# A change to a kernel

A Trainium2 kernel in Tile. Each change is traced through the code before it is run; then its result is given, and at the end why.

## The inputs

From the reference program:

~~~python
D_MODEL = 1024
BATCH = 1
SEQ = 512
DEPTH = 2
GRID_W = 64
CTX_LEN = 256
N_BRANCH = 4
MIX_W = D_MODEL // 2
HEAD_DIM = 64
S5_GROUP_CH = 16
S5_GROUPS = MIX_W // S5_GROUP_CH
S5_STATE = 64
S5_DT_MIN = 1e-3
S5_DT_MAX = 1e-1
CONV_W = 3
NA_HEADS = MIX_W // HEAD_DIM
NA_ROWS = 8
NA_COLS = 16
GQA_Q_HEADS = MIX_W // HEAD_DIM
GQA_KV_HEADS = 2
GQA_KV_W = GQA_KV_HEADS * HEAD_DIM
ATTN_BLOCK = 128
WINDOW = 128
ROPE_BASE = 10000.0
ROPE_PAIRS = HEAD_DIM // 4
EPS = 1e-6
NEG_INF = -1e30
BRANCH_NAMES = ("s5", "conv", "na", "gqa")
PROJ_LAYOUT = (
    ("s5_u", MIX_W), ("s5_gate", MIX_W),
    ("conv_v", MIX_W), ("conv_b", MIX_W), ("conv_c", MIX_W), ("conv_gate", MIX_W),
    ("na_q", MIX_W), ("na_k", MIX_W), ("na_v", MIX_W), ("na_gate", MIX_W),
    ("gqa_q", MIX_W), ("gqa_k", GQA_KV_W), ("gqa_v", GQA_KV_W), ("gqa_gate", MIX_W),
    ("merge_s5", D_MODEL), ("merge_conv", D_MODEL), ("merge_na", D_MODEL), ("merge_gqa", D_MODEL),
)
~~~

The reference program's inputs, by name, type and shape:

~~~text
x: float32 [1, 512, 1024]
c: float32 [1, 1024]
ctx: float32 [1, 256, 1024]
c_ctx: float32 [1024]
norm_g: float32 [2, 1024]
w_ada: float32 [2, 1024, 3072]
b_ada: float32 [2, 3072]
w_in: float32 [2, 1024, 10496]
s5_a_re: float32 [2, 2, 32, 64]
s5_a_im: float32 [2, 2, 32, 64]
s5_log_dt: float32 [2, 2, 32]
s5_b_re: float32 [2, 2, 32, 64, 16]
s5_b_im: float32 [2, 2, 32, 64, 16]
s5_c_re: float32 [2, 2, 32, 16, 64]
s5_c_im: float32 [2, 2, 32, 16, 64]
s5_d: float32 [2, 32, 16]
s5_w_glu: float32 [2, 512, 512]
conv_w: float32 [2, 3, 512]
conv_b: float32 [2, 512]
na_q_g: float32 [2, 64]
na_k_g: float32 [2, 64]
na_rel_bias: float32 [2, 8, 15, 31]
gqa_q_g: float32 [2, 64]
gqa_k_g: float32 [2, 64]
gqa_sink: float32 [2, 8]
w_br: float32 [2, 4, 512, 1024]
w_out: float32 [2, 1024, 1024]
~~~

## The kernel

This version passes the check below. Parts that the changes do not touch are left out, as marked.

~~~python
import math
from contextlib import ExitStack
import numpy as np
import concourse.bacc as bacc
import concourse.bass as bass
import concourse.tile as tile
from concourse import mybir
from concourse.bass_utils import run_bass_kernel_spmd
F32 = mybir.dt.float32
F32R = mybir.dt.float32r
AF = mybir.ActivationFunctionType
OP = mybir.AluOpType
PSUM = bass.MemoryType.PSUM
L = 2
D = 1024
SEQ = 512
CTX = 256
TOK = CTX + SEQ
NEG = -1e30
EPS = 1e-6
KD = D // 128
U_BR, U_OUT, U_GLU, N_UNITS = 82, 98, 106, 108
S5_U, S5_GATE, CV_V, CV_B, CV_C, CV_GATE = 0, 4, 8, 12, 16, 20
NA_Q, NA_K, NA_V, NA_GATE, GQ_Q, GQ_K, GQ_V, GQ_GATE, MERGE = 24, 28, 32, 36, 40, 44, 45, 46, 50
C_BADA, C_G, C_CONVB, C_CONVW, C_NAQ, C_NAK, C_GQQ, C_GQK, C_SINK, N_COLS = 0, 24, 32, 36, 48, 49, 50, 51, 52, 60
B_S5, B_CONV, B_NA, B_GQA = 0, 1, 2, 3
NA_KEYS = [(0, 2), (0, 3), (1, 4), (2, 4)]
Q = 8
NCH = TOK // Q
CC = CTX // Q
SG = 4
TWO_PI_4 = [1.5703125, 0.00048375129699707031, 7.5495336018e-08]
def layouts(x, c, ctx, c_ctx, norm_g, w_ada, b_ada, w_in, s5_a_re, s5_a_im, s5_log_dt,
# ... lines 34 to 37 left out
    xc = np.concatenate([ctx[0], x[0]], axis=0)
# ... lines 39 to 41 left out
    cols = np.zeros((L, 128, N_COLS), f)
# ... lines 43 to 46 left out
    for n, g in ((C_NAQ, na_q_g), (C_NAK, na_k_g), (C_GQQ, gqa_q_g), (C_GQK, gqa_k_g)):
        cols[:, :, n] = np.tile(g, (1, 2))
# ... lines 49 to 52 left out
    br = w_br.reshape(L, 4, 4, 128, 8, 128).transpose(0, 1, 4, 3, 2, 5)
    wu[:, 82:98] = br.reshape(L, 16, 2, 128, 4, 128).transpose(0, 1, 3, 2, 4, 5).reshape(L, 16, 128, 8, 128)
    wu[:, 98:106] = w_out.reshape(L, KD, 128, 8, 128).transpose(0, 3, 2, 1, 4)
    gl = s5_w_glu.reshape(L, 4, 128, 4, 128).transpose(0, 3, 2, 1, 4)
    wu[:, 106:108] = gl.reshape(L, 2, 2, 128, 4, 128).transpose(0, 1, 3, 2, 4, 5).reshape(L, 2, 128, 8, 128)
    a["wu"] = wu.reshape(L, N_UNITS, 128, D)
    sp = np.empty((L, 128, 3, 2, 32), f)
    for n, p in enumerate((s5_a_re, s5_a_im)):
        sp[:, :, n] = np.tile(p.transpose(0, 3, 1, 2), (1, 2, 1, 1))
# ... lines 62 to 73 left out
    r, cl = np.divmod(np.arange(128), 16)
    bias = np.full((L, 8, 4, 128, 384), NEG, f)
    for j, (k0, k1) in enumerate(NA_KEYS):
        qr, qc = r, j * 16 + cl
        kr = np.concatenate([r for _ in range(k0, k1)])
        kc = np.concatenate([b * 16 + cl for b in range(k0, k1)])
# ... lines 80 to 100 left out
    cos, sin = np.cos(ang).astype(f).T, np.sin(ang).astype(f).T
    k[:, 1285:1797] = np.tile(cos, (4, 1))
    k[:, 1797:2309] = np.concatenate([-sin, sin, -sin, sin], axis=0)
    a["kc"] = k
    return a
class Net:
    def __init__(self, tc, nc, ap, ctx, dbg):
        self.tc, self.nc, self.ap, self.dbg = tc, nc, ap, dbg
# ... lines 109 to 125 stand in the diff
    def t3(self, pool, name, tag=None, bufs=None, dt=F32):
        return pool.tile([128, TOK], dt, name=name, tag=tag or name, bufs=bufs)
    def unit(self, l, i):
        nc, p = self.nc, self.perm
        with self.tc.high_priority():
            raw = p.tile([128, D], F32, name="wraw", bufs=2)
            nc.sync.dma_start(raw, self.ap["wu"][l, i])
            hi = p.tile([128, D], F32R, name="whi", bufs=2)
            lo = p.tile([128, D], F32R, name="wlo", bufs=2)
            nc.scalar.copy(hi, raw)
            self.lo_eng.tensor_tensor(lo, raw, hi.bitcast(F32), op=OP.subtract)
        return hi, lo
# ... lines 138 to 141 left out
    def dense(self, w, k0, nk, xh, xl, parts):
        nc = self.nc
        out = {}
        for q in parts:
            s = slice(CTX, TOK) if q == "l" else slice(0, CTX)
            o = self.ps.tile([128, 512], F32, name="p" + q, bufs=2 if q == "l" else 1)
            out[q] = o[:, :s.stop - s.start]
            n = 0
            for k in range(nk):
                c = slice((k0 + k) * 128, (k0 + k + 1) * 128)
                for a, b in ((w[0], xh), (w[0], xl), (w[1], xh)):
                    nc.tensor.matmul(out[q], a[:, c], b[k][:, s], start=n == 0, stop=n == 3 * nk - 1)
                    n += 1
        return out
    def proj(self, l, i, parts):
        return self.dense(self.unit(l, i), 0, KD, self.hh, self.hl, parts)
    @staticmethod
    def span(parts):
        return slice(0 if "c" in parts else CTX, TOK if "l" in parts else CTX)
    @staticmethod
    def sl(q):
        return slice(CTX, TOK) if q == "l" else slice(0, CTX)
# ... lines 164 to 171 stand in the diff
            nc.sync.dma_start(cv, self.ap["cv"].rearrange("a b -> () a b").to_broadcast([128, 2, D]))
            nc.scalar.activation(sc, cv, AF.Tanh, scale=0.5)
            nc.vector.scalar_tensor_tensor(sc.rearrange("p a b -> p (a b)"), sc.rearrange("p a b -> p (a b)"), 1.0,
                                           cv.rearrange("p a b -> p (a b)"), op0=OP.add, op1=OP.mult)
            nc.vector.tensor_scalar(sc, sc, 0.5, None, op0=OP.mult)
        self.siluc = sc
    def adaln(self, l, pool, blocks, vecs):
        nc = self.nc
        if l not in self.mod:
            self.mod[l] = self.perm.tile([128, 24, 2], F32, name=f"mod{l}")
        m = self.mod[l]
        for b in blocks:
            w = pool.tile([128, D], F32, name="wada", bufs=2)
            nc.sync.dma_start(w, self.ap["wada"][l, b])
            for v in vecs:
                j = pool.tile([128, D], F32, name="wadaj", bufs=1)
                nc.vector.scalar_tensor_tensor(j, w, 1.0, self.siluc[:, v], op0=OP.mult, op1=OP.mult,
                                               accum_out=m[:, b, v:v + 1])
        s = slice(blocks[0], blocks[-1] + 1)
        badd = self.cols[:, l, C_BADA + s.start:C_BADA + s.stop]
        for v in vecs:
            nc.vector.tensor_tensor(m[:, s, v], m[:, s, v], badd, op=OP.add)
            if s.start == 8:
                nc.vector.scalar_tensor_tensor(m[:, s, v], m[:, s, v], 1.0, self.cols[:, l, C_G:C_G + 8],
                                               op0=OP.add, op1=OP.mult)
            if s.start == 16:
                nc.vector.tensor_scalar(m[:, s, v], m[:, s, v], 0.25, None, op0=OP.mult)
    def norm(self, l, pool, xs, q):
        nc = self.nc
        n = self.sl(q).stop - self.sl(q).start
        nb = n // 128
        v = 0 if q == "l" else 1
        sums = self.ps.tile([128, 512], F32, name="M")
        for k in range(KD):
            sq = pool.tile([128, 512], F32, name="nsq", bufs=2)[:, :n]
            nc.scalar.activation(sq, xs[k], AF.Square)
            if k == 0:
                keep = []
            keep.append(sq)
            for b in range(nb):
                nc.tensor.matmul(sums[:, b * 8 + k:b * 8 + k + 1], sq[:, b * 128:(b + 1) * 128], self.ones[:, 0:1],
                                 start=True, stop=True)
        t = pool.tile([128, 8], F32, name="ntiny", bufs=4)
        nc.vector.tensor_reduce(t[:, :nb], sums[:, :8 * nb].rearrange("p (b k) -> p b k", k=8),
                                axis=mybir.AxisListType.X, op=OP.add)
        nc.vector.tensor_scalar(t[:, :nb], t[:, :nb], 1.0 / D, EPS, op0=OP.mult, op1=OP.add)
        r = pool.tile([128, 8], F32, name="ntiny", bufs=4)
        nc.gpsimd.tensor_tensor(r[:, :nb], t[:, :nb], self.mhalf.to_broadcast([128, nb]), op=OP.pow)
        rb = self.ps.tile([128, 512], F32, name="T", bufs=2)
        for b in range(nb):
            nc.tensor.transpose(rb[:, b * 128:(b + 1) * 128], r[:, b:b + 1].to_broadcast([128, 128]), self.ident)
        rs = pool.tile([128, 512], F32, name="nrs", bufs=1)[:, :n]
        nc.scalar.copy(rs, rb[:, :n])
        m = self.mod[l]
        s = self.sl(q)
        for k in range(KD):
            h = pool.tile([128, 512], F32, name="nh", bufs=3)[:, :n]
            nc.gpsimd.tensor_tensor(h, xs[k], rs, op=OP.mult)
            nc.vector.tensor_scalar(h, h, m[:, 8 + k, v:v + 1], m[:, k, v:v + 1], op0=OP.mult, op1=OP.add)
            self.split(self.hh[k][:, s], self.hl[k][:, s], h)
    def new_h(self):
# ... lines 233 to 243 stand in the diff
        if scale == 1.0:
# ... lines 245 to 281 stand in the diff
            d = dst[:, self.sl(q)]
            if q == "l" and na:
                nc.scalar.copy(d.rearrange("p (b r c) -> p r b c", b=4, r=8),
                               z[q].rearrange("p (r b c) -> p r b c", r=8, b=4))
            else:
                nc.scalar.copy(d, z[q])
    def qk_unit(self, l, pool, blk, gain, parts, na, scale, stacks):
        nc = self.nc
        sp = self.span(parts)
        b0 = sp.start // 128
        nb = 6 - b0
        z = self.proj(l, blk, parts)
        raw = self.t3(pool, "qraw", tag="qt", bufs=5)
        self.evac(raw, z, parts, na)
        sq = self.t3(pool, "qsq", tag="qt", bufs=5)
        nc.gpsimd.tensor_tensor(sq[:, sp], raw[:, sp], raw[:, sp], op=OP.mult)
        sums = self.ps.tile([128, 512], F32, name="M")
        for b in range(nb):
            c = (b0 + b) * 128
            nc.tensor.matmul(sums[:, 2 * b:2 * b + 2], sq[:, c:c + 128], self.blk1, start=True, stop=True)
        t = pool.tile([128, 12], F32, name="qtiny", bufs=4)
        s2 = 1.0 / (scale * scale)
        nc.vector.tensor_scalar(t[:, :2 * nb], sums[:, :2 * nb], s2 / 64, EPS * s2, op0=OP.mult, op1=OP.add)
        r = pool.tile([128, 12], F32, name="qtiny", bufs=4)
        nc.gpsimd.tensor_tensor(r[:, :2 * nb], t[:, :2 * nb], self.mhalf.to_broadcast([128, 2 * nb]), op=OP.pow)
        rw = self.t3(pool, "qrw", tag="qt", bufs=5)
        nc.gpsimd.tensor_copy(rw[:, :nb * 128].rearrange("p (b c) -> p b c", c=64),
                              r[:, :2 * nb][:, :, None].to_broadcast([128, 2 * nb, 64]))
        n = self.t3(pool, "qn", tag="qt", bufs=5)
        g = self.cols[:, l, gain:gain + 1]
        for q in parts:
            s = self.sl(q)
            rb = self.ps.tile([128, 512], F32, name="T", bufs=2)
            for b in range(s.start // 128, s.stop // 128):
                nc.tensor.transpose(rb[:, b * 128 - s.start:b * 128 - s.start + 128],
                                    rw[:, (b - b0) * 128:(b - b0 + 1) * 128], self.ident)
            nc.vector.scalar_tensor_tensor(n[:, s], raw[:, s], g, rb[:, :s.stop - s.start], op0=OP.mult, op1=OP.mult)
        if not na:
            sw = self.t3(pool, "qsw", tag="qt", bufs=5)
            s = self.sl("l")
            for a, b in ((0, 32), (32, 0), (64, 96), (96, 64)):
                nc.sync.dma_start(sw[a:a + 32, s], n[b:b + 32, s])
            nc.gpsimd.tensor_tensor(n[:, s], n[:, s], self.cos, op=OP.mult)
            nc.gpsimd.tensor_tensor(sw[:, s], sw[:, s], self.sin, op=OP.mult)
            nc.vector.tensor_tensor(n[:, s], n[:, s], sw[:, s], op=OP.add)
        hi, lo = self.t3(pool, "qhi", bufs=1, dt=F32R), self.t3(pool, "qlo", bufs=1, dt=F32R)
        self.split(hi[:, sp], lo[:, sp], n[:, sp])
        for dst, part, src, h in stacks:
            s = (hi if src == "h" else lo)[h * 64:(h + 1) * 64, sp]
            nc.sync.dma_start(dst[part * 64:(part + 1) * 64, sp].bitcast(F32), s.bitcast(F32))
    def k_stacks(self, pool):
        kh = [self.t3(pool, f"kh{h}", bufs=1, dt=F32R) for h in range(2)]
        kl = [self.t3(pool, f"kl{h}", bufs=1, dt=F32R) for h in range(2)]
        return kh, kl, [(d[h], a, s, h) for d, s in ((kh, "h"), (kl, "l")) for h in range(2) for a in range(2)]
    def q_stacks(self, pool):
        qs = [self.t3(pool, f"qs{h}", bufs=1, dt=F32R) for h in range(2)]
        return qs, [(qs[h], a, s, h) for h in range(2) for a, s in ((0, "h"), (1, "l"))]
    def v_unit(self, l, pool, blk, na):
        nc = self.nc
        z = self.proj(l, blk, "cl")
        raw = self.t3(pool, "vraw", tag="qt", bufs=5)
        self.evac(raw, z, "cl", na)
        vh = pool.tile([128, 6, 128], F32R, name="vh", bufs=1)
        vl = pool.tile([128, 6, 128], F32R, name="vl", bufs=1)
        for b0, b1 in ((0, 2), (2, 6)):
            o = self.ps.tile([128, 512], F32, name="T", bufs=2)
            for b in range(b0, b1):
                nc.tensor.transpose(o[:, (b - b0) * 128:(b - b0 + 1) * 128], raw[:, b * 128:(b + 1) * 128], self.ident)
            n = (b1 - b0) * 128
            self.split(vh[:, b0:b1].rearrange("p b c -> p (b c)"), vl[:, b0:b1].rearrange("p b c -> p (b c)"), o[:, :n])
        return vh, vl
    def attend(self, pool, qs, kh, kl, vh, vl, vc, qtok, k0, k1, bias, sink, dst):
        nc = self.nc
        n = (k1 - k0) * 128
        S = self.ps.tile([128, 1024], F32, name="S")
        qa = qs[:, qtok:qtok + 128]
        for i, k in enumerate((kh, kl)):
            if n:
                nc.tensor.matmul(S[:, 512 - n:512], qa, k[:, CTX + k0 * 128:CTX + k1 * 128], start=i == 0, stop=i == 1)
        for i, k in enumerate((kh, kl)):
            nc.tensor.matmul(S[:, 512:768], qa, k[:, :CTX], start=i == 0, stop=i == 1)
# ... lines 363 to 379 left out
        nb = (k1 - k0) + 2
        for b0 in range(0, nb, 4):
            b1 = min(nb, b0 + 4)
            T = self.ps.tile([128, 512], F32, name="T", bufs=2)
            for b in range(b0, b1):
                nc.tensor.transpose(T[:, (b - b0) * 128:(b - b0 + 1) * 128], s[:, a + b * 128:a + (b + 1) * 128], self.ident)
            c = slice(b0 * 128, b1 * 128)
            self.split(ph[:, c], pl[:, c], T[:, :(b1 - b0) * 128])
        o = self.ps.tile([128, 512], F32, name="M")
        i = 0
        for b in range(nb):
            vb = 2 + k0 + b if b < k1 - k0 else b - (k1 - k0)
            c = slice(b * 128, (b + 1) * 128)
            for v, p in ((vh, ph), (vh, pl), (vl, ph)):
                nc.tensor.matmul(o[:64, :128], v[:, vb, vc:vc + 64], p[:, c], start=i == 0, stop=i == 3 * nb - 1)
                i += 1
        dst(o[:64, :128])
    def store_y(self, y, h, j, na):
        nc = self.nc
        part = y[h * 64:(h + 1) * 64]
        def f(o):
            if j < 0:
                nc.scalar.copy(part[:, (j + 2) * 128:(j + 3) * 128], o)
            elif na:
                nc.scalar.copy(part[:, CTX:].rearrange("p (r b c) -> p b r c", r=8, b=4)[:, j],
                               o.rearrange("p (r c) -> p r c", c=16))
# ... lines 406 to 465 stand in the diff
        n = 2 * ng
        raw = pool.tile([128, 3, 2, ng], F32, name="sraw", bufs=1)
        for d in range(2):
            nc.sync.dma_start(raw[:, :, d], self.ap["s5p"][l][:, :, d, g0:g0 + ng])
        flat = lambda i: raw[:, i].rearrange("p d g -> p (d g)")
        are, aim, ldt = flat(0), flat(1), flat(2)
        cnt = [0]
        def T(k=1, keep=None):
# ... lines 474 to 512 left out
        sq = tt(ts(aq, -1.0, 2.0, OP.mult, OP.add), q, OP.mult, out=T(keep="sq"))
        sn = tt(tt(s0, cq, OP.mult), tt(c0, sq, OP.mult), OP.add, out=T(keep="sn"))
        cs = tt(tt(c0, cq, OP.mult), tt(s0, sq, OP.mult), OP.subtract, out=T(keep="cs"))
        P = {}
# ... lines 517 to 519 left out
        tt(mag, cs, OP.mult, out=pr[:, 1])
        tt(mag, sn, OP.mult, out=pi[:, 1])
# ... lines 522 to 566 left out
        for t_ in (bi_, ai_):
            f = t_.rearrange("p a b -> p (a b)")
            V.tensor_scalar(f, f, self.sigma, None, op0=OP.mult)
        rho = mag
# ... lines 571 to 587 stand in the diff
        ng = P["ng"]
        c0 = g0 - P["g0"]
        m, gm = divmod(g0, 8)
        W = SG * NCH
        T3 = lambda: self.t3(pool, "s5", tag="s5", bufs=self.ns5)
        u = T3()
        uf = u[:, :W].rearrange("p (g c) -> p g c", g=SG)
        ub = u[:, W:].rearrange("p (g c) -> p g c", g=SG)
        for g in range(SG):
# ... lines 597 to 600 left out
        mt = pool.tile([128, 4, 2, SG, 16], F32, name="smt", bufs=1)
# ... lines 602 to 638 left out
            o = self.ps.tile([128, 512], F32, name="T", bufs=2)
# ... lines 640 to 646 left out
            o = self.ps.tile([128, 512], F32, name="T", bufs=2)
# ... lines 648 to 659 left out
        C, S = T3(), T3()
        t1 = T3()
        v4 = lambda t: t.rearrange("p (e a b) -> p e a b", e=2 * SG, a=12)
        for d in range(2):
            cs = slice(d * ng + c0, d * ng + c0 + SG)
            half = lambda t: v4(t)[:, d * SG:(d + 1) * SG]
            A = lambda t: t[:, 0:12, cs].rearrange("p a e -> p e a")[:, :, :, None].to_broadcast([128, SG, 12, 8])
# ... lines 667 to 680 left out
            o = self.ps.tile([128, 512], F32, name="T", bufs=2)
# ... lines 682 to 684 left out
        xs = T3()
# ... lines 686 to 688 left out
        G.tensor_tensor(xs, xs, S, op=OP.mult)
        V.tensor_tensor(x, x, xs, op=OP.add)
        gt = T3()
        V.tensor_tensor_scan(gt, R, x, 0.0, op0=OP.mult, op1=OP.add)
# ... lines 693 to 695 left out
        V.tensor_tensor(gt, gt, C, op=OP.mult)
        G.tensor_tensor(gs, gs, S, op=OP.mult)
# ... lines 698 to 704 left out
        V.tensor_tensor(hv[:, 1, :, CC:], av[:, 1, :, CC - 1:NCH - 1][:, :, ::-1], bv[:, 1, :, CC - 1:NCH - 1][:, :, ::-1],
                        op=OP.subtract)
        a = CC if l == L - 1 else 0
        o = self.ps.tile([128, 512], F32, name="T", bufs=2)
        for g in range(SG):
            og = o[:, g * NCH + a:(g + 1) * NCH]
            nc.tensor.matmul(og, TT[:, g], uf[:, g, a:], start=True, stop=False)
            nc.tensor.matmul(og, WO[:, 0, g, 1:9].rearrange("p k i -> p (k i)"), hv[:, 0, g, a:], start=False, stop=False)
            nc.tensor.matmul(og, WO[:, 1, g, 0:8].rearrange("p k i -> p (k i)"), hv[:, 1, g, a:], start=False, stop=True)
        yo = T3()
# ... lines 715 to 733 stand in the diff
                yv = y.rearrange("p (t c) -> p t c", t=Q)
                for g in range(8):
                    nc.sync.dma_start(yv[g * 16:(g + 1) * 16, :, a:],
                                      yd[m, :, g].rearrange("(t o) c -> o t c", o=16)[:, :, a:])
                q = self.t3(pool, "s5", tag="s5", bufs=self.ns5)
                qv = q.rearrange("p (t c) -> p t c", t=Q)
# ... lines 740 to 753 stand in the diff
        for i in range(2):
            w = self.unit(l, U_GLU + i)
# ... lines 756 to 791 stand in the diff
        sp = self.span(parts)
        ah = [self.t3(pool, f"ah{k}", dt=F32R) for k in range(KD)]
        al = [self.t3(pool, f"al{k}", dt=F32R) for k in range(KD)]
        for k in range(KD):
            self.split(ah[k][:, sp], al[k][:, sp], acc[k][:, sp])
        for m in range(8):
            x = xnew(m)
            nc.sync.dma_start(x[:, sp], xold(m)[:, sp])
            z = self.dense(self.unit(l, U_OUT + m), 0, KD, ah, al, parts)
            for q in parts:
                nc.vector.scalar_tensor_tensor(x[:, self.sl(q)], z[q], self.mod[l][:, 16 + m, (0 if q == "l" else 1):(1 if q == "l" else 2)],
                                               x[:, self.sl(q)], op0=OP.mult, op1=OP.add)
def body(tc, nc, ap, dbg=()):
    with ExitStack() as ctx:
        net = Net(tc, nc, ap, ctx, dbg)
# ... lines 807 to 839 stand in the diff
                if l < L - 1:
                    for m in range(8):
                        nc.sync.dma_start(xd[m], xn[m])
                        net.dump(f"x{l}{m}", xn[m])
                    with tc.tile_pool(name=f"nm_{l}", bufs=1) as p:
                        for q in "cl":
                            net.norm(l + 1, p, [x[:, net.sl(q)] for x in xn], q)
                else:
                    for m in range(8):
                        nc.sync.dma_start(ap["out"][m], xn[m][:, CTX:])
# ... lines 850 to 866 left out
~~~

## The check

Each version is built for the chip and then run in the instruction-level simulator with its race detector on. The run must end, and the outputs must be finite and agree with the reference within bounds. A version can fail by a data race, a semaphore race, a deadlock, NaN or inf, wrong values, a read of memory that it has not written, or a refusal by the build. The simulator fills memory that was never written with NaN and refuses most reads of bytes that still belong to an earlier tile. Tile gives a tile its slot at its first write; tiles of one tag take their slots in the order in which the code first writes them, while other ready work may be reordered; a deadlock over slots is found when the kernel is built.

## Change 1, to the kernel above

~~~diff
--- before.py
+++ after.py
@@ -109,17 +109,19 @@
         pool = lambda name, **k: ctx.enter_context(tc.tile_pool(name=name, bufs=1, **k))
         self.perm = pool("perm")
         self.ps = pool("ps", space=PSUM)
-        nc_ = self.perm.tile([128, 2309], F32, name="kc")
-        nc.sync.dma_start(nc_, ap["kc"])
-        k = nc_
+        k = self.perm.tile([128, 133], F32, name="kc")
+        nc.sync.dma_start(k, ap["kc"][:, :133])
         self.sigma, self.mhalf, self.econst = k[:, 0:1], k[:, 1:2], k[:, 2:3]
         self.blk1, self.ident = k[:, 3:5], k[:, 5:133]
-        self.gmask, self.gmask3, self.zeros = k[:, 133:773], k[:, 773:1285], k[:, 901:1157]
-        self.cos, self.sin = k[:, 1285:1797], k[:, 1797:2309]
         self.cols = self.perm.tile([128, L, N_COLS], F32, name="cols")
         nc.sync.dma_start(self.cols, ap["cols"].rearrange("l p n -> p l n"))
         self.mod = {}
         self.gd = {}
+    def attention_constants(self, pool):
+        k = pool.tile([128, 2176], F32, name="kb")
+        self.nc.sync.dma_start(k, self.ap["kc"][:, 133:])
+        self.gmask, self.gmask3, self.zeros = k[:, 0:640], k[:, 640:1152], k[:, 768:1024]
+        self.cos, self.sin = k[:, 1152:1664], k[:, 1664:2176]
     def dump(self, name, t):
         if name in self.dbg:
             self.nc.sync.dma_start(self.ap[name], t)
@@ -164,8 +166,8 @@
     def split(self, hi, lo, src, e=None):
         self.nc.scalar.copy(hi, src)
         (e or self.nc.vector).tensor_tensor(lo, src, hi.bitcast(F32), op=OP.subtract)
-    def silu_c(self):
-        nc, p = self.nc, self.perm
+    def silu_c(self, p):
+        nc = self.nc
         sc = p.tile([128, 2, D], F32, name="siluc")
         with self.tc.tile_pool(name="sc", bufs=1) as q:
             cv = q.tile([128, 2, D], F32, name="cvb")
@@ -233,11 +235,12 @@
         p = self.perm
         self.hh = [self.t3(p, f"hh{k}", dt=F32R) for k in range(KD)]
         self.hl = [self.t3(p, f"hl{k}", dt=F32R) for k in range(KD)]
-    def gate(self, l, i, br, m, y, parts, scale=1.0, order="r"):
-        nc, p = self.nc, self.perm
+    def gate(self, l, pool, i, br, m, y, parts, scale=1.0, tags=(("gt", 2), ("ghi", 1), ("glo", 1))):
+        nc, p = self.nc, pool
         sp = self.span(parts)
         z = self.proj(l, i, parts)
-        t = self.t3(p, "gt", bufs=2)
+        (n0, b0), (n1, b1), (n2, b2) = tags
+        t = self.t3(p, n0, bufs=b0)
         for q in parts:
             nc.scalar.activation(t[:, self.sl(q)], z[q], AF.Tanh, scale=0.5)
             nc.vector.scalar_tensor_tensor(t[:, self.sl(q)], t[:, self.sl(q)], 1.0, z[q], op0=OP.add, op1=OP.mult)
@@ -245,37 +248,40 @@
             nc.gpsimd.tensor_tensor(t[:, sp], t[:, sp], y[:, sp], op=OP.mult)
         else:
             nc.vector.scalar_tensor_tensor(t[:, sp], t[:, sp], scale, y[:, sp], op0=OP.mult, op1=OP.mult)
-        hi, lo = self.t3(p, "ghi", bufs=1, dt=F32R), self.t3(p, "glo", bufs=1, dt=F32R)
+        hi, lo = self.t3(p, n1, bufs=b1, dt=F32R), self.t3(p, n2, bufs=b2, dt=F32R)
         self.split(hi[:, sp], lo[:, sp], t[:, sp])
         if (l, br) not in self.gd:
             self.gd[l, br] = self.tc.dram_tile([4, 2, 128, TOK], F32, name=f"gd{l}{br}")
         g = self.gd[l, br]
         nc.sync.dma_start(g[m, 0][:, sp], hi[:, sp].bitcast(F32))
         nc.sync.dma_start(g[m, 1][:, sp], lo[:, sp].bitcast(F32))
-    def conv(self, l, pool, parts):
+    def conv(self, l, pool, parts, m):
         nc = self.nc
         sp = self.span(parts)
-        for m in range(4):
-            z = self.proj(l, CV_V + m, parts)
-            v = self.t3(pool, "cvv", bufs=1)
-            for q in parts:
-                nc.scalar.copy(v[:, self.sl(q)], z[q])
-            z = self.proj(l, CV_C + m, parts)
-            for q in parts:
-                nc.vector.tensor_tensor(v[:, self.sl(q)], z[q], v[:, self.sl(q)], op=OP.mult)
-            y = self.t3(pool, "cvy", bufs=1)
-            w = lambda t: self.cols[:, l, C_CONVW + 4 * t + m:C_CONVW + 4 * t + m + 1]
-            nc.vector.tensor_scalar(y[:, sp], v[:, sp], w(1), self.cols[:, l, C_CONVB + m:C_CONVB + m + 1],
-                                    op0=OP.mult, op1=OP.add)
-            for q in parts:
-                s = self.sl(q)
-                a, b = slice(s.start, s.stop - 1), slice(s.start + 1, s.stop)
-                nc.vector.scalar_tensor_tensor(y[:, b], v[:, a], w(0), y[:, b], op0=OP.mult, op1=OP.add)
-                nc.vector.scalar_tensor_tensor(y[:, a], v[:, b], w(2), y[:, a], op0=OP.mult, op1=OP.add)
-            z = self.proj(l, CV_B + m, parts)
-            for q in parts:
-                nc.vector.tensor_tensor(y[:, self.sl(q)], z[q], y[:, self.sl(q)], op=OP.mult)
-            self.gate(l, CV_GATE + m, B_CONV, m, y, parts)
+        z = self.proj(l, CV_V + m, parts)
+        v = self.t3(pool, "cvv", bufs=1)
+        for q in parts:
+            nc.scalar.copy(v[:, self.sl(q)], z[q])
+        yield
+        z = self.proj(l, CV_C + m, parts)
+        for q in parts:
+            nc.vector.tensor_tensor(v[:, self.sl(q)], z[q], v[:, self.sl(q)], op=OP.mult)
+        y = self.t3(pool, "cvy", bufs=1)
+        w = lambda t: self.cols[:, l, C_CONVW + 4 * t + m:C_CONVW + 4 * t + m + 1]
+        nc.vector.tensor_scalar(y[:, sp], v[:, sp], w(1), self.cols[:, l, C_CONVB + m:C_CONVB + m + 1],
+                                op0=OP.mult, op1=OP.add)
+        for q in parts:
+            s = self.sl(q)
+            a, b = slice(s.start, s.stop - 1), slice(s.start + 1, s.stop)
+            nc.vector.scalar_tensor_tensor(y[:, b], v[:, a], w(0), y[:, b], op0=OP.mult, op1=OP.add)
+            nc.vector.scalar_tensor_tensor(y[:, a], v[:, b], w(2), y[:, a], op0=OP.mult, op1=OP.add)
+        yield
+        z = self.proj(l, CV_B + m, parts)
+        for q in parts:
+            nc.vector.tensor_tensor(y[:, self.sl(q)], z[q], y[:, self.sl(q)], op=OP.mult)
+        yield
+        self.gate(l, pool, CV_GATE + m, B_CONV, m, y, parts)
+        yield
     def evac(self, dst, z, parts, na):
         nc = self.nc
         for q in parts:
@@ -406,60 +412,113 @@
             else:
                 nc.scalar.copy(part[:, CTX + j * 128:CTX + (j + 1) * 128], o)
         return f
-    def na(self, l, pool, parts):
-        nc = self.nc
+    def na_setup(self, pool):
+        self.biases, self.nbias = [], 0
         for i in range(3):
-            b = pool.tile([128, 640], F32, name=f"bias{i}", bufs=1)
-            nc.gpsimd.memset(b[:, 384:], 0.0)
-            if i == 0:
-                biases = []
-            biases.append(b)
-        nbias = 0
-        for m in range(4):
-            kh, kl, ks = self.k_stacks(pool)
-            self.qk_unit(l, pool, NA_K + m, C_NAK, "cl", True, 1.0, ks)
-            vh, vl = self.v_unit(l, pool, NA_V + m, True)
-            qs, qst = self.q_stacks(pool)
-            self.qk_unit(l, pool, NA_Q + m, C_NAQ, parts, True, 0.125, qst)
-            y = self.t3(pool, "y", bufs=2)
-            for h in range(2):
-                for j in range(4):
-                    b = biases[nbias % 3]
-                    nbias += 1
-                    k0, k1 = NA_KEYS[j]
-                    a = 384 - (k1 - k0) * 128
-                    nc.sync.dma_start(b[:, a:384], self.ap["bias"][l, 2 * m + h, j][:, a:])
-                    self.attend(pool, qs[h], kh[h], kl[h], vh, vl, h * 64, CTX + j * 128, k0, k1, b[:, a:],
-                                None, self.store_y(y, h, j, True))
-                if "c" in parts:
-                    for j in (-2, -1):
-                        self.attend(pool, qs[h], kh[h], kl[h], vh, vl, h * 64, (j + 2) * 128, 0, 0, self.zeros,
-                                    None, self.store_y(y, h, j, True))
-            self.dump(f"yna{l}{m}", y)
-            self.gate(l, NA_GATE + m, B_NA, m, y, parts)
-    def gqa(self, l, pool, parts):
-        nc = self.nc
-        kh, kl, ks = self.k_stacks(pool)
+            b = pool.tile([128, 640], F32, name=f"bias{i}")
+            self.nc.gpsimd.memset(b[:, 384:], 0.0)
+            self.biases.append(b)
+    def na_k(self, l, pool, m, A):
+        A["kh"], A["kl"], ks = self.k_stacks(pool)
+        self.qk_unit(l, pool, NA_K + m, C_NAK, "cl", True, 1.0, ks)
+    def na_v(self, l, pool, m, A):
+        A["vh"], A["vl"] = self.v_unit(l, pool, NA_V + m, True)
+    def na_q(self, l, pool, m, parts, A):
+        A["qs"], qst = self.q_stacks(pool)
+        self.qk_unit(l, pool, NA_Q + m, C_NAQ, parts, True, 0.125, qst)
+    def na_tiles(self, l, pool, m, parts, A):
+        nc = self.nc
+        A["y"] = y = self.t3(pool, "y", bufs=2)
+        for h in range(2):
+            args = (pool, A["qs"][h], A["kh"][h], A["kl"][h], A["vh"], A["vl"], h * 64)
+            for j in range(4):
+                b = self.biases[self.nbias % 3]
+                self.nbias += 1
+                k0, k1 = NA_KEYS[j]
+                a = 384 - (k1 - k0) * 128
+                nc.sync.dma_start(b[:, a:384], self.ap["bias"][l, 2 * m + h, j][:, a:])
+                self.attend(*args, CTX + j * 128, k0, k1, b[:, a:], None, self.store_y(y, h, j, True))
+                yield
+            if "c" in parts:
+                for j in (-2, -1):
+                    self.attend(*args, (j + 2) * 128, 0, 0, self.zeros, None, self.store_y(y, h, j, True))
+                    yield
+        self.dump(f"yna{l}{m}", y)
+    def gqa_kv(self, l, pool, A):
+        A["kh"], A["kl"], ks = self.k_stacks(pool)
         self.qk_unit(l, pool, GQ_K, C_GQK, "cl", False, 1.0, ks)
-        vh, vl = self.v_unit(l, pool, GQ_V, False)
-        for m in range(4):
-            qs, qst = self.q_stacks(pool)
-            self.qk_unit(l, pool, GQ_Q + m, C_GQQ, parts, False, 0.125, qst)
-            y = self.t3(pool, "y", bufs=2)
-            kv = m // 2
-            for h in range(2):
-                sink = self.cols[:, l, C_SINK + 2 * m + h:C_SINK + 2 * m + h + 1]
-                for j in range(4):
-                    k0, k1 = max(0, j - 1), min(4, j + 2)
-                    mask = self.gmask3 if j == 3 else self.gmask[:, 128 if j == 0 else 0:]
-                    self.attend(pool, qs[h], kh[kv], kl[kv], vh, vl, kv * 64, CTX + j * 128, k0, k1, mask, sink,
-                                self.store_y(y, h, j, False))
-                if "c" in parts:
-                    for j in (-2, -1):
-                        self.attend(pool, qs[h], kh[kv], kl[kv], vh, vl, kv * 64, (j + 2) * 128, 0, 0, self.zeros,
-                                    sink, self.store_y(y, h, j, False))
-            self.dump(f"ygq{l}{m}", y)
-            self.gate(l, GQ_GATE + m, B_GQA, m, y, parts)
+        yield
+        A["vh"], A["vl"] = self.v_unit(l, pool, GQ_V, False)
+        yield
+    def gqa_q(self, l, pool, m, parts, A):
+        A["qs"], qst = self.q_stacks(pool)
+        self.qk_unit(l, pool, GQ_Q + m, C_GQQ, parts, False, 0.125, qst)
+    def gqa_tiles(self, l, pool, m, parts, A):
+        A["y"] = y = self.t3(pool, "y", bufs=2)
+        kv = m // 2
+        for h in range(2):
+            sink = self.cols[:, l, C_SINK + 2 * m + h:C_SINK + 2 * m + h + 1]
+            args = (pool, A["qs"][h], A["kh"][kv], A["kl"][kv], A["vh"], A["vl"], kv * 64)
+            for j in range(4):
+                k0, k1 = max(0, j - 1), min(4, j + 2)
+                mask = self.gmask3 if j == 3 else self.gmask[:, 128 if j == 0 else 0:]
+                self.attend(*args, CTX + j * 128, k0, k1, mask, sink, self.store_y(y, h, j, False))
+                yield
+            if "c" in parts:
+                for j in (-2, -1):
+                    self.attend(*args, (j + 2) * 128, 0, 0, self.zeros, sink, self.store_y(y, h, j, False))
+                    yield
+        self.dump(f"ygq{l}{m}", y)
+    def front(self, l, pool, parts):
+        self.attention_constants(pool)
+        self.na_setup(pool)
+        A = [{} for _ in range(8)]
+        def one(f, *a):
+            f(*a)
+            yield
+        def gate(m):
+            i, br = (NA_GATE, B_NA) if m < 4 else (GQ_GATE, B_GQA)
+            return one(lambda: self.gate(l, pool, i + m % 4, br, m % 4, A[m]["y"], parts))
+        def qkv(m):
+            yield from one(self.na_k, l, pool, m, A[m])
+            yield from one(self.na_v, l, pool, m, A[m])
+            yield from one(self.na_q, l, pool, m, parts, A[m])
+        def gq(m):
+            if m == 0:
+                yield from self.gqa_kv(l, pool, A[4])
+            else:
+                for n in ("kh", "kl", "vh", "vl"):
+                    A[4 + m][n] = A[4][n]
+            yield from one(self.gqa_q, l, pool, m, parts, A[4 + m])
+        conv = lambda m: self.conv(l, pool, parts, m)
+        su = lambda m: one(self.s5_u, l, pool, m)
+        for _ in qkv(0):
+            pass
+        dense = [[qkv(1), conv(0)], [qkv(2), conv(1)], [qkv(3), gate(0)], [gq(0), gate(1), su(0)], [gq(1), gate(2), conv(2)],
+                 [gq(2), gate(3), conv(3)], [gq(3), gate(4), su(1)], [gate(5), su(2), su(3), gate(6)]]
+        for m in range(8):
+            tiles = self.na_tiles(l, pool, m, parts, A[m]) if m < 4 else self.gqa_tiles(l, pool, m - 4, parts, A[m])
+            nt = 2 * (4 + 2 * ("c" in parts))
+            units = [u for g in dense[m] for u in [g]]
+            self.weave(tiles, nt, units, self.units_in[m])
+        for _ in gate(7):
+            pass
+    units_in = [7, 7, 4, 5, 6, 6, 3, 4]
+    @staticmethod
+    def weave(a, na, gens, nb):
+        def chain():
+            for g in gens:
+                yield from g
+        b = chain()
+        done = 0
+        for i in range(na):
+            next(a, None)
+            while done < nb * (i + 1) // na:
+                next(b, None)
+                done += 1
+        for g in (a, b):
+            for _ in g:
+                pass
     def s5_prep(self, l, pool, g0, ng):
         nc = self.nc
         V, G = nc.vector, nc.gpsimd
@@ -571,17 +630,16 @@
         for st in range(3):
             rho = tt(rho, rho, OP.mult, out=T(keep=f"rho{st}"))
         return dict(pr=pr, pi=pi, fr=fr, fi=fi, br=br_, bi=bi_, ar=ar_, ai=ai_, rho=rho, g0=g0, ng=ng)
-    def s5_u(self, l, pool):
-        nc = self.nc
-        d = self.tc.dram_tile([4, 128, TOK], F32, name=f"ud{l}")
-        for m in range(4):
-            z = self.proj(l, S5_U + m, "cl")
-            u = self.t3(pool, "s5", tag="s5", bufs=self.ns5)
-            uv = u.rearrange("p (s c) -> p s c", s=Q)
-            nc.scalar.copy(uv[:, :, :CC], z["c"].rearrange("p (c s) -> p s c", s=Q))
-            nc.scalar.copy(uv[:, :, CC:], z["l"].rearrange("p (c s) -> p s c", s=Q))
-            nc.sync.dma_start(d[m], u)
-        return d
+    def s5_u(self, l, pool, m):
+        nc = self.nc
+        if m == 0:
+            self.ud = self.tc.dram_tile([4, 128, TOK], F32, name=f"ud{l}")
+        z = self.proj(l, S5_U + m, "cl")
+        u = self.t3(pool, "u", bufs=1)
+        uv = u.rearrange("p (s c) -> p s c", s=Q)
+        nc.scalar.copy(uv[:, :, :CC], z["c"].rearrange("p (c s) -> p s c", s=Q))
+        nc.scalar.copy(uv[:, :, CC:], z["l"].rearrange("p (c s) -> p s c", s=Q))
+        nc.sync.dma_start(self.ud[m], u)
     def s5_half(self, l, pool, P, g0, ud, yd):
         nc = self.nc
         V, G = nc.vector, nc.gpsimd
@@ -715,19 +773,17 @@
         yv = yo[:, :W].rearrange("p (g c) -> p g c", g=SG)[:, :, a:]
         nc.scalar.copy(yv, o[:, :W].rearrange("p (g c) -> p g c", g=SG)[:, :, a:])
         nc.sync.dma_start(yd[m, :, gm:gm + SG, a:], yv)
-    def s5(self, l, pool, parts):
-        nc = self.nc
-        sp = self.span(parts)
-        self.ns5 = 12
-        ud = self.s5_u(l, pool)
+    def s5_steps(self, l, pool, parts):
+        nc = self.nc
+        self.ns5 = 8
         yd = self.tc.dram_tile([4, 128, 8, NCH], F32, name=f"yd{l}")
-        g2, gh, gl = [], [], []
+        self.g2 = []
         a = CC if l == L - 1 else 0
-        PG = 16
+        PG = 8
         for g0 in range(0, 32, SG):
             if g0 % PG == 0:
                 P = self.s5_prep(l, pool, g0, PG)
-            self.s5_half(l, pool, P, g0, ud, yd)
+            self.s5_half(l, pool, P, g0, self.ud, yd)
             if g0 % 8 == 8 - SG:
                 m = g0 // 8
                 y = self.t3(pool, "s5", tag="s5", bufs=self.ns5)
@@ -740,14 +796,19 @@
                 self.dump(f"ys5{l}{m}", y)
                 va = lambda t: t[:, :, a:]
                 nc.scalar.activation(va(qv), va(yv), AF.Square)
-                nc.gpsimd.tensor_scalar(va(qv), va(qv), 0.044715, 1.0, op0=OP.mult, op1=OP.add)
-                nc.gpsimd.tensor_tensor(va(qv), va(qv), va(yv), op=OP.mult)
+                nc.vector.tensor_scalar(va(qv), va(qv), 0.044715, 1.0, op0=OP.mult, op1=OP.add)
+                nc.vector.tensor_tensor(va(qv), va(qv), va(yv), op=OP.mult)
                 nc.scalar.activation(va(qv), va(qv), AF.Tanh, scale=math.sqrt(2 / math.pi))
                 g = self.t3(pool, f"g2{m}")
                 nc.vector.scalar_tensor_tensor(g.rearrange("p (c t) -> p t c", t=Q)[:, :, a:], va(qv), 1.0, va(yv),
                                                op0=OP.add, op1=OP.mult)
-                g2.append(g)
-        for g in g2:
+                self.g2.append(g)
+            yield
+    def s5_glu(self, l, pool, parts):
+        nc = self.nc
+        sp = self.span(parts)
+        gh, gl = [], []
+        for g in self.g2:
             h_, l_ = (self.t3(pool, "s5", tag="s5", bufs=self.ns5, dt=F32R) for n in "hl")
             self.split(h_[:, sp], l_[:, sp], g[:, sp])
             gh.append(h_), gl.append(l_)
@@ -756,36 +817,51 @@
             for j in range(2):
                 m = 2 * i + j
                 z = self.dense(w, 4 * j, 4, gh, gl, parts)
-                t = self.t3(pool, "s5", tag="s5", bufs=self.ns5)
+                t = self.t3(pool, "mt", bufs=3)
                 for q in parts:
                     nc.scalar.activation(t[:, self.sl(q)], z[q], AF.Tanh, scale=0.25)
-                nc.vector.scalar_tensor_tensor(t[:, sp], t[:, sp], 1.0, g2[m][:, sp], op0=OP.add, op1=OP.mult)
-                self.dump(f"yglu{l}{m}", t)
-                self.gate(l, S5_GATE + m, B_S5, m, t, parts, scale=0.25)
-    def back(self, l, pa, pool, parts):
+                nc.vector.scalar_tensor_tensor(self.g2[m][:, sp], t[:, sp], 1.0, self.g2[m][:, sp], op0=OP.add, op1=OP.mult)
+                self.dump(f"yglu{l}{m}", self.g2[m])
+    def s5_gates(self, l, pool, parts):
+        for m in range(4):
+            self.gate(l, pool, S5_GATE + m, B_S5, m, self.g2[m], parts, scale=0.25,
+                      tags=(("mt", 3), ("s5", self.ns5), ("s5", self.ns5)))
+    def merge(self, l, pool, br, parts, acc):
         nc = self.nc
         sp = self.span(parts)
-        acc = [self.t3(pa, f"acc{k}") for k in range(KD)]
-        for n, br in enumerate((B_CONV, B_NA, B_GQA, B_S5)):
-            gh, gl = [], []
-            for m in range(4):
-                for lst, i, nm in ((gh, 0, "gh"), (gl, 1, "gl")):
-                    t = self.t3(pool, f"{nm}{m}", dt=F32R, bufs=1)
-                    nc.sync.dma_start(t[:, sp].bitcast(F32), self.gd[l, br][m, i][:, sp])
-                    lst.append(t)
-            for m in range(8):
-                z = self.proj(l, MERGE + br * 8 + m, parts)
-                t = self.t3(pool, "mt", bufs=3)
-                for q in parts:
-                    nc.scalar.activation(t[:, self.sl(q)], z[q], AF.Tanh, scale=0.5)
-                if m % 2 == 0:
-                    w = self.unit(l, U_BR + br * 4 + m // 2)
-                b = self.dense(w, 4 * (m % 2), 4, gh, gl, parts)
-                dst = acc[m] if n == 0 else t
-                for q in parts:
-                    nc.vector.scalar_tensor_tensor(dst[:, self.sl(q)], t[:, self.sl(q)], 1.0, b[q], op0=OP.add, op1=OP.mult)
-                if n:
-                    nc.gpsimd.tensor_tensor(acc[m][:, sp], acc[m][:, sp], t[:, sp], op=OP.add)
+        first = not acc
+        gh, gl = [], []
+        for m in range(4):
+            for lst, i, nm in ((gh, 0, "gh"), (gl, 1, "gl")):
+                t = self.t3(pool, f"{nm}{m}", dt=F32R, bufs=1)
+                nc.sync.dma_start(t[:, sp].bitcast(F32), self.gd[l, br][m, i][:, sp])
+                lst.append(t)
+        for m in range(8):
+            z = self.proj(l, MERGE + br * 8 + m, parts)
+            t = self.t3(pool, "mt", bufs=3)
+            for q in parts:
+                nc.scalar.activation(t[:, self.sl(q)], z[q], AF.Tanh, scale=0.5)
+            if m % 2 == 0:
+                w = self.unit(l, U_BR + br * 4 + m // 2)
+            b = self.dense(w, 4 * (m % 2), 4, gh, gl, parts)
+            if first:
+                acc.append(self.t3(self.pacc, f"acc{m}"))
+            dst = acc[m] if first else t
+            for q in parts:
+                nc.vector.scalar_tensor_tensor(dst[:, self.sl(q)], t[:, self.sl(q)], 1.0, b[q], op0=OP.add, op1=OP.mult)
+            if not first:
+                nc.gpsimd.tensor_tensor(acc[m][:, sp], acc[m][:, sp], t[:, sp], op=OP.add)
+            yield
+    def back(self, l, pool, parts):
+        acc = []
+        def merges():
+            for br in (B_CONV, B_NA, B_GQA):
+                yield from self.merge(l, pool, br, parts, acc)
+        self.weave(self.s5_steps(l, pool, parts), 32 // SG, [merges()], 24)
+        self.s5_glu(l, pool, parts)
+        self.s5_gates(l, pool, parts)
+        for _ in self.merge(l, pool, B_S5, parts, acc):
+            pass
         return acc
     def final(self, l, pool, acc, parts, xold, xnew):
         nc = self.nc
@@ -807,33 +883,34 @@
         net.ones = net.perm.tile([128, 1], F32, name="ones")
         nc.vector.memset(net.ones, 1.0)
         net.new_h()
-        net.silu_c()
         xd = tc.dram_tile([KD, 128, TOK], F32, name="xd")
-        with tc.tile_pool(name="pro", bufs=1) as p:
-            xs = [net.t3(p, f"x{k}") for k in range(KD)]
-            for k in range(KD):
-                nc.sync.dma_start(xs[k], ap["xc"][:, k])
-            for v, q in ((0, "l"), (1, "c")):
-                net.adaln(0, p, range(0, 8), (v,))
-                net.adaln(0, p, range(8, 16), (v,))
-                net.norm(0, p, [x[:, net.sl(q)] for x in xs], q)
         for l in range(L):
             parts = "cl" if l < L - 1 else "l"
-            with tc.tile_pool(name=f"s5_{l}", bufs=1) as p:
-                net.s5(l, p, parts)
-                net.conv(l, p, parts)
+            with ExitStack() as c1:
+                if l == 0:
+                    ps_ = c1.enter_context(tc.tile_pool(name="silu", bufs=1))
+                    net.silu_c(ps_)
+                    with tc.tile_pool(name="pro", bufs=1) as p:
+                        xs = [net.t3(p, f"x{k}") for k in range(KD)]
+                        for k in range(KD):
+                            nc.sync.dma_start(xs[k], ap["xc"][:, k])
+                        for v, q in ((0, "l"), (1, "c")):
+                            net.adaln(0, p, range(0, 8), (v,))
+                            net.adaln(0, p, range(8, 16), (v,))
+                            net.norm(0, p, [x[:, net.sl(q)] for x in xs], q)
+                p = c1.enter_context(tc.tile_pool(name=f"at_{l}", bufs=1))
+                net.front(l, p, parts)
                 if l == 0:
                     net.adaln(0, p, range(16, 24), (0, 1))
-            with tc.tile_pool(name=f"at_{l}", bufs=1) as p:
-                net.na(l, p, parts)
-                net.gqa(l, p, parts)
-                if l == 0:
                     for b in range(0, 24, 8):
                         net.adaln(1, p, range(b, b + 8), (0, 1) if b < 16 else (0,))
-            with tc.tile_pool(name=f"ac_{l}", bufs=1) as pa:
+            with ExitStack() as stack:
+                pa = stack.enter_context(tc.tile_pool(name=f"ac_{l}", bufs=1))
+                net.pacc = pa
                 with tc.tile_pool(name=f"bk_{l}", bufs=1) as p:
-                    acc = net.back(l, pa, p, parts)
-                xn = [net.t3(pa, f"xn{m}") for m in range(8)]
+                    acc = net.back(l, p, parts)
+                px = stack.enter_context(tc.tile_pool(name=f"xn_{l}", bufs=1))
+                xn = [net.t3(px, f"xn{m}") for m in range(8)]
                 with tc.tile_pool(name=f"fin_{l}", bufs=1) as p:
                     net.final(l, p, acc, parts, (lambda m: ap["xc"][:, m]) if l == 0 else (lambda m: xd[m]),
                               lambda m: xn[m])
~~~

### Trace

1. The hunks, in the diff's order.
- `__init__`: `kc` shrinks to [128,133]; `gmask`, `gmask3`, `zeros`, `cos` and `sin` move to a new tile `kb` [128,2176] in the attention pool.
- `silu_c`: `siluc` comes from a passed pool.
- `gate`: pool and the three tags become arguments; `conv` becomes a generator for one `m`, with tags `cvv` and `cvy` at one slot each.
- `na` and `gqa` are cut into pieces; `front` weaves the attention tiles of step m with the K, V and Q of step m+1, conv, gates and `s5_u`. Tags touched include `kh*`, `kl*`, `qs*`, `vh`, `vl` (all `bufs=1`), `y` (2), `qt` (5), PSUM `S`, `T`, `M`, `pl`, `pc`.
- `s5_u`: one `m` per call, tag `u` with one slot, `self.ud` in DRAM.
- `s5_steps`: `ns5` goes from 12 to 8 and `PG` from 16 to 8.
- GELU ops move from GpSimd to VectorE; `s5_glu` is split off.
- GLU result is written into `g2[m]` in place; the S5 gates use tags `mt` and `s5`; `merge` is woven with `s5_steps`.
- `body`: new pools `silu` and `xn_l`; the phases are reordered.

2. Are the constant offsets right? Subtracting 133 from the old columns gives 133:773 → 0:640, 773:1285 → 640:1152, 901:1157 → 768:1024, 1285:1797 → 1152:1664 and 1797:2309 → 1664:2176. The width is 2309 − 133 = 2176. `front` calls `attention_constants` first, before any reader. All five views match.

3. The weave for layer 0, m = 0. Here `parts = "cl"`, so `nt = 12` and `units_in[0] = 7`. The target `7*(i+1)//12` runs 0, 1, 1, 2, 2, 3, 4, 4, 5, 5, 6, 7. The tiles are h=0 for i = 0..5 and h=1 for i = 6..11. The units are `na_k(1)` after i=1, `na_v(1)` after i=3, `na_q(1)` after i=5, and the four conv pieces after i = 6, 8, 10 and 11. The count 3 + 4 = 7 agrees with the constant.

4. Do the new K, V and Q tiles need slots that later code still reads?
- `k_stacks` makes `kh{h}` and `kl{h}` with `bufs=1`, `v_unit` makes `vh` and `vl` with `bufs=1`, and `q_stacks` makes `qs{h}` with `bufs=1`.
- `A[0]` and `A[1]` hold different tiles of the same tags, so no data is overwritten.
- A new tile gets its slot at its first write, and only after every reader of the old tile has run.
- The old `kh0` is read until i=5. The old `kh1`, `qs1`, `vh` and `vl` are read until i=11.

Each first write of a new `kh0`, `kh1`, `qs1`, `vh` or `vl` is therefore held until later code has finished. This is harmless only if those later readers need nothing that the held instruction keeps.

5. `na_k(1)`, traced after i=1. Its last lines are `nc.sync.dma_start(dst[part * 64:...], ...)` from `qhi` and `qlo` into the new `kh0`, `kh1`, `kl0` and `kl1`. Those DMAs are held until i=5 and i=11, and meanwhile keep `qhi` and `qlo` (`bufs=1`). The printed lines of `attend` do not use these tags, and lines 363 to 379 are left out. Ready work may pass the held DMAs, so this unit alone shows no cycle.

6. `na_v(1)`, traced after i=3. Its loop reads:
- `o = self.ps.tile([128, 512], F32, name="T", bufs=2)`, once for blocks (0,2) and once for (2,6);
- `nc.tensor.transpose(o[...], raw[...], self.ident)` writes each one;
- `self.split(vh[:, b0:b1]..., vl[:, b0:b1]..., o[:, :n])` is the only reader.

The first instruction of `split`, `nc.scalar.copy(hi, src)`, is the first write of the new `vh`. It needs the single `vh` slot. The old `vh` is released only after its last reader, `nc.tensor.matmul(o[:64, :128], v[:, vb, vc:vc + 64], p[:, c], ...)` in tile i=11. Both `T` tiles of `v_unit` stay live until then, and they fill both slots of the tag.

7. Do tiles i=4..11 need `T`? `attend` has `T = self.ps.tile([128, 512], F32, name="T", bufs=2)` in the same pool `self.ps` under the same name, and so the same tag. Tile i=4 is h=0, j=−2 with k0 = k1 = 0, so `nb = 2` and it takes one `T`. Its matmuls on `vh` read `ph` and `pl`, which are split out of that `T`. Tiles of one tag are first written in code order, so the `T` of i=4 comes after the two `T` tiles of `v_unit` and cannot jump ahead of them. The chain is:
- `T` of i=4 needs the release of the first `T` of `v_unit`;
- that release needs the copy into the new `vh`;
- that copy needs the release of the old `vh`;
- that release needs the PV matmuls of i=4;
- those matmuls need `T` of i=4.

The cycle is closed, and it does not depend on timing.

8. Does the layer-1 weave differ? With `parts = "l"`, `nt = 8`, and `7*(i+1)//8` runs 0, 1, 2, 3, so `na_v(1)` lands after i=2 with five tiles still to come. The same cycle forms. The count `units_in[2] = 4` for qkv(3) and gate(0) also puts `na_v` mid-stream. `gq(1)` to `gq(3)` reuse `A[4]`'s K and V, but a new `qs` is written while the old is being read. That holds `qhi` and `qlo` only, as in step 5.

9. The back half, briefly.
- `s5_glu` takes 8 `s5` tiles for `gh` and `gl`, which fits `ns5 = 8` once the step tiles are released; `t` now uses `mt`.
- The in-place `scalar_tensor_tensor` on `g2[m]` is an exact elementwise overlap, and `gh` and `gl` are split out before it.
- `gate` for S5 takes two `s5` slots after the last dense read of `gh` and `gl`.
- Whether `s5_half` lives within 8 slots depends on lines that are left out.
- `self.ud` is made at `su(0)`, and all four `m` are written in `front` before `back` reads them.
- `merge` reads `gd` for the conv, NA and GQA branches, all written in `front`.

10. Space. `at_0` gains `kb` (8704 B), the gate tiles (4 × 3072 B), `cvv`, `cvy` and `u` (3 × 3072 B), beside `silu` (8192 B). `perm` loses `siluc`, the gate tiles and most of `kc`, nearly the same amount, so the net growth is about 9 KiB. In `back`, eight `acc` tiles (24 KiB), eight `gh`/`gl` tiles, `mt`, `g2` and eight `s5` tiles now coexist with the prep tiles. The prep sizes are left out, so the total cannot be formed.

11. Weighing. The slot cycle of steps 6 and 7 over `T` and `vh` rests on printed lines and holds on every schedule. It arises in the first weave of layer 0, before the back half is scheduled. A lack of SBUF space is possible but not shown, and it ranks below. A deadlock over slots is found when the kernel is built, so the forecast is that this version stops there with a deadlock and never runs.

Verdict before the run: it deadlocks (chance of passing: 3 in 100).

### Result

The version deadlocked.

~~~text
DeadlockException: Deadlock detected!
Tile kh1_799 (needed by I-893, InstDMACopy from kernel.py::337) is waiting for a slot of tag 'kh1' (without tag= or offset=, a tile's tag is its name) of pool 'at_0' (bufs=1); all of that tag's slots are held by kh1_450.
Tile vh_1037 (needed by I-1042, InstTensorCopy from kernel.py::167) is waiting for a slot of tag 'vh' (without tag= or offset=, a tile's tag is its name) of pool 'at_0' (bufs=1); all of that tag's slots are held by vh_609.
Tile kl1_801 (needed by I-897, InstDMACopy from kernel.py::337) is waiting for a slot of tag 'kl1' (without tag= or offset=, a tile's tag is its name) of pool 'at_0' (bufs=1); all of that tag's slots are held by kl1_452.
Tile T_1063 (needed by I-1064, InstMatmult from kernel.py::391) is waiting for a slot of tag 'T' (without tag= or offset=, a tile's tag is its name) of pool 'ps' (bufs=2); all of that tag's slots are held by T_1039, T_1044.
Tile S_1335 (needed by I-1336, InstMatmult from kernel.py::366) is waiting for a slot of tag 'S' (without tag= or offset=, a tile's tag is its name) of pool 'ps' (bufs=1); all of that tag's slots are held by S_1292.
Tile s_1297 (needed by I-1299, InstCustomDveAnt from kernel.py::372) is waiting for a slot of tag 's' (without tag= or offset=, a tile's tag is its name) of pool 'at_0' (bufs=3); all of that tag's slots are held by s_1054, s_1079, s_1202.
Tile pc_1920 (needed by I-1921, InstMatmult from kernel.py::155) is waiting for a slot of tag 'pc' (without tag= or offset=, a tile's tag is its name) of pool 'ps' (bufs=1); all of that tag's slots are held by pc_1744.
Tile whi_2170 (needed by I-2172, InstTensorCopy from kernel.py::137) is waiting for a slot of tag 'whi' (without tag= or offset=, a tile's tag is its name) of pool 'perm' (bufs=2); all of that tag's slots are held by whi_1916, whi_2041.
[cut]
~~~

## Trying a fix

Steps 6 and 7: vh_1037 waits for vh_609 while T_1039 and T_1044 block T_1063. vh and vl need two slots; closing at_0 before adaln pays for them. Likewise y has two slots, so gate(m-2) must precede weave m's K, which queues behind M. The message is cut.

~~~diff
--- before.py
+++ after.py
@@ -348,6 +348,6 @@
         raw = self.t3(pool, "vraw", tag="qt", bufs=5)
         self.evac(raw, z, "cl", na)
-        vh = pool.tile([128, 6, 128], F32R, name="vh", bufs=1)
-        vl = pool.tile([128, 6, 128], F32R, name="vl", bufs=1)
+        vh = pool.tile([128, 6, 128], F32R, name="vh", bufs=2)
+        vl = pool.tile([128, 6, 128], F32R, name="vl", bufs=2)
         for b0, b1 in ((0, 2), (2, 6)):
             o = self.ps.tile([128, 512], F32, name="T", bufs=2)
@@ -495,6 +495,6 @@
         for _ in qkv(0):
             pass
-        dense = [[qkv(1), conv(0)], [qkv(2), conv(1)], [qkv(3), gate(0)], [gq(0), gate(1), su(0)], [gq(1), gate(2), conv(2)],
-                 [gq(2), gate(3), conv(3)], [gq(3), gate(4), su(1)], [gate(5), su(2), su(3), gate(6)]]
+        dense = [[qkv(1), conv(0)], [qkv(2), conv(1)], [gate(0), qkv(3)], [gate(1), gq(0), su(0)], [gate(2), gq(1), conv(2)],
+                 [gate(3), gq(2), conv(3)], [gate(4), gq(3), su(1)], [gate(5), su(2), su(3), gate(6)]]
         for m in range(8):
             tiles = self.na_tiles(l, pool, m, parts, A[m]) if m < 4 else self.gqa_tiles(l, pool, m - 4, parts, A[m])
@@ -899,7 +899,8 @@
                             net.adaln(0, p, range(8, 16), (v,))
                             net.norm(0, p, [x[:, net.sl(q)] for x in xs], q)
-                p = c1.enter_context(tc.tile_pool(name=f"at_{l}", bufs=1))
-                net.front(l, p, parts)
+                with tc.tile_pool(name=f"at_{l}", bufs=1) as p:
+                    net.front(l, p, parts)
                 if l == 0:
+                    p = c1.enter_context(tc.tile_pool(name="ad", bufs=1))
                     net.adaln(0, p, range(16, 24), (0, 1))
                     for b in range(0, 24, 8):
~~~

V(m+1) takes the slot that V(m-1) has left, so both T tiles drain. Gates free y without needing M or T. The second vh and vl cost 6144 B, while wada and wadaj, 12288 B, leave at_0. K and Q DMAs still wait, holding qhi, qlo and one qt slot, which no tile of that weave needs. The main risk is the back half: eight s5 slots rest on left-out lines, and its space total cannot be formed. Chance of passing: 66 in 100.

The patched version passed the check.

The run confirms that the patched version builds and passes; it was not run on a chip. The patch cures the fault and keeps `na_v` woven. It gives up some freedom: `wada` and `wadaj` may now wait for bytes of `at_0`. The gate order and the separate pool `ad` were not run alone, so neither the cycle over `y` nor the need for space is proven. The forecast's main risk, the back half, did not appear.

## Why change 1 failed

The rule is Tile's slot rule as the check states it: a slot comes at the first write, and first writes of one tag keep code order. A holder is released after its last use. In the kernel before the change, `v_unit` of step m+1 stood after every `attend` of step m, so no tile that still had to read the old `vh` came behind its `T` tiles.

On a chip. The build stops while the instructions are being ordered, so no program exists and nothing reaches a chip.

The trace in hindsight. Steps 6 and 7 decided it, and the message names the same waits. The trace lists `y` (2 slots) and never checks it. At m = 2 the first write of the new `y` waits for `gate(0)` while its input holds the single `M` slot. `gate(0)` takes its `pc` after those of `qkv(3)`, and `qkv(3)` needs `M` for `sums` before `vraw` gets its turn in `qt` and frees `pc`. By reading, this is a second cycle, which the earlier gates remove; no run tested it alone. The try's "must precede weave m's K" is stricter than this cycle asks: a gate placed between K and V would already take `pc` before V does. Weaves 4 to 6 weave in no K or V, so the same cycle does not form there, and their new gate order is not shown to be needed.

Step 5's doubt is settled: the patched version keeps `na_k` and `na_q` woven with single-slot `kh`, `kl` and `qs`, so the waits on kh1 and kl1 are no cycle of their own. It also leaves the back half as the change wrote it, so `ns5 = 8` and the space there hold, which steps 9 and 10 had left open. Whether `at_0` would have fitted without the separate pool `ad` is not run. Step 8's layer-1 cycle was not run apart from layer 0's; the listed SBUF waits are in `at_0` and `perm`.

To carry over. When a change weaves the producer of the next step between the consumers of the current one, list each tag whose slots are all still in use when the producer first writes it, and the slots that the producer holds while that write waits. If a later consumer of the old tile needs one of those held tags and all its slots are taken, the build deadlocks. Make the same list for the tiles that the consumers themselves write, as with `y`: what a consumer holds while it waits must not be needed, directly or through the order of another tag, by the instruction that frees its slot.
